# A change to a kernel

A Trainium2 kernel in Tile. Each change is traced through the code before it is run; then its result is given, and at the end why.

## The inputs

From the reference program:

~~~python
D_MODEL = 1024
BATCH = 1
SEQ = 512
DEPTH = 1
N_MEM = 256
GRID_W = 64
HY_W = 512
NA_HEADS = 8
NA_HEAD_DIM = 64
NA_W = NA_HEADS * NA_HEAD_DIM
NA_WIN_ROWS = 8
NA_WIN_COLS = 16
SC_W = 512
XA_HEADS = 4
XA_HEAD_DIM = D_MODEL // XA_HEADS
D_FF = 2816
HY_ORDER = 2
HY_EMB = 33
HY_HIDDEN = 64
HY_FAST_DECAY = 0.3
HY_SLOW_DECAY = 1.5
HY_TARGET = 1e-2
N_BRANCH = 3
EPS = 1e-6
PROJ_W = 3 * HY_W + 3 * NA_W + 3 * SC_W + N_BRANCH * D_MODEL
N_META = 16
BLK = 128
META_BLK = BLK
MLA_HEADS = 6
MLA_Q_RANK = 256
MLA_KV_RANK = 128
MLA_NOPE = 64
MLA_ROPE = 32
MLA_V = 64
ROPE_THETA = 10000.0
DIFF_HEADS = 4
DIFF_QK = 32
DIFF_V = 2 * DIFF_QK
SWA_HEADS = 6
SWA_KV_HEADS = 2
SWA_HD = 64
WINDOW = 128
REL_BUCKETS = 32
REL_MAX_DIST = 128
N_BIAS_HEADS = DIFF_HEADS + SWA_HEADS
D_FF_2 = -(-(8 * D_MODEL) // (3 * 256)) * 256
NEG_INF = -1e30
D_IN = sum(IN_WIDTHS)
IN_OFFSETS = tuple(sum(IN_WIDTHS[:i + 1]) for i in range(len(IN_WIDTHS) - 1))
_drawn_inputs = setup_inputs
def setup_inputs(seed=0):
    out = dict(first_inputs(seed))
    for name, value in second_inputs(seed + 1).items():
        if name != "x":
            out[name + "_2"] = value
    return out
def setup_inputs(seed=0):
    import zlib
    import numpy as np
    out = dict(_drawn_inputs(seed))
    spreads = {}
    factors = {'gate_bias': 8.0,
     'hy_b1': 8.0,
     'hy_b2': 8.0,
     'hy_freq': 8.0,
     'na_rpb': 8.0,
     'attn_norm_2': 8.0,
     'mla_q_norm_2': 8.0,
     'mla_kv_norm_2': 8.0,
     'diff_lambda_2': 64.0,
     'diff_subln_2': 45.752,
     'swa_sinks_2': 8.0,
     'ffn_norm_2': 6.951,
     'final_norm_2': 8.103}
    for name, (base, spread) in spreads.items():
        noise = np.random.default_rng([zlib.crc32(name.encode()), seed]).standard_normal(out[name].shape)
        drawn = base * np.exp(spread * noise) if base else spread * noise
        out[name] = __import__('jax').numpy.asarray(drawn.astype(out[name].dtype))
    for name, factor in factors.items():
        out[name] = (out[name] * factor).astype(out[name].dtype)
    return out
~~~

## The kernel

This version passes the check below. Parts that the changes do not touch are left out, as marked.

~~~python
import math
from contextlib import ExitStack, contextmanager
import numpy as np
import concourse.bass as bass
import concourse.tile as tile
from concourse import mybir
F32 = mybir.dt.float32
F32R = mybir.dt.float32r
I32 = mybir.dt.int32
BF16 = mybir.dt.bfloat16
AF = mybir.ActivationFunctionType
ALU = mybir.AluOpType
# ... lines 13 to 15 left out
L = 512
# ... lines 17 to 20 left out
EPS = 1e-6
NEG = -1e30
NMETA = 16
NKEY = NMETA + L
# ... lines 25 to 27 left out
def _vec_layout():
# ... lines 29 to 32 left out
    at, off = {}, 0
    for name, n in parts:
        at[name] = off
# ... lines 36 to 44 left out
def _constants():
# ... lines 46 to 78 left out
    u = np.arange(NKEY)[None, :]
    n = 400 + p - u
    c["causal"] = np.where(n >= 0, 0.0, NEG).astype(np.float32)
    c["window"] = np.where((n >= 0) & (n < 128), 0.0, NEG).astype(np.float32)[:, 272:528].copy()
    c["ident"] = np.eye(128, dtype=np.float32)
    return c
def prepare(inputs):
# ... lines 86 to 88 left out
    parts = [g["gate_bias"][0], g["hy_short_w"][0], g["sc_conv_w"][0], g["ffn_conv"][0], g["mla_q_norm_2"][0],
             g["mla_kv_norm_2"][0]]
    a["vec"] = np.concatenate([col(v) for v in parts], axis=1)
# ... lines 92 to 115 left out
    sq = np.concatenate([np.concatenate([sq0 + (0 * 3 + i) * 64 + hd, sq0 + (3 + i) * 64 + hd]) for i in range(3)])
    order = np.concatenate([np.arange(kv0, kv0 + 128), np.arange(dk0, dk0 + 256), np.arange(sk0, sk0 + 128),
                            np.arange(q0, q0 + 256), np.arange(dq0, dq0 + 256), sq,
# ... lines 119 to 128 left out
    u = np.arange(NKEY)[None, :]
# ... lines 130 to 136 left out
class Weights:
    def __init__(self, hi, lo):
        self.hi, self.lo = hi, lo
class Build:
# ... lines 141 to 146 left out
    def banks(self, ctx, **kinds):
        self.nbanks = self.tc.tile_pool(name="banks%d" % self.nphase, bufs=1, space=PSUM, reuse_waits="tile")
        self.nphase += 1
        self.psum = ctx.enter_context(self.nbanks)
        self.kinds = {k: (names, n) for names, n in kinds.items() for k in names.split("_")}
    def bank(self, shape, kind):
        names, n = self.kinds[kind]
        return self.psum.tile(shape, F32, tag=names, name="ps_" + kind, bufs=n)
# ... lines 155 to 165 left out
    def vec(self, name, i):
        o = VEC_AT[name] + i
        return self.vecs[:, o:o + 1]
    def copy(self, out, in_, scale=1.0):
        self.nc.scalar.activation(out=out, in_=in_, func=AF.Copy, scale=scale)
    def split(self, hi, lo, src):
        self.nc.scalar.activation(out=hi, in_=src, func=AF.Copy)
        self.nc.vector.tensor_tensor(out=lo, in0=src, in1=hi.bitcast(F32), op=ALU.subtract)
    def use_ring(self, base, more=None):
        self.rings = [(base, 3)] * 3
        self.stages = [(base, 2)] * 2
        if more is not None:
# ... lines 178 to 180 left out
    def wload(self, parts, n):
        nc = self.nc
        pool, bufs = self.stages[self.stage_turn % len(self.stages)]
        self.stage_turn += 1
        st = pool.tile([128, 1024], F32, tag="wst", name="wst", bufs=bufs)
        for src, at, k, m in parts:
            nc.sync.dma_start(out=st[:, at:at + k * m].rearrange("p (k m) -> p k m", k=k), in_=src)
        ring, bufs = self.rings[self.ring_turn % len(self.rings)]
        self.ring_turn += 1
        hi = ring.tile([128, 1024], F32R, tag="whi", name="whi", bufs=bufs)
        lo = ring.tile([128, 1024], F32R, tag="wlo", name="wlo", bufs=bufs)
        nc.scalar.activation(out=hi[:, :n], in_=st[:, :n], func=AF.Copy)
        self.lo_turn += 1
        pooled = self.plan.pop(0) if self.plan else self.lo_turn % 3 == 0
        eng = nc.gpsimd if pooled else nc.vector
        eng.tensor_tensor(out=lo[:, :n], in0=st[:, :n], in1=hi[:, :n].bitcast(F32), op=ALU.subtract)
        return hi, lo
    def wcol(self, w, c0, ncol=128, k0=0, nk=8):
        src = w[k0 * 128:(k0 + nk) * 128, c0:c0 + ncol].rearrange("(k p) n -> p k n", p=128)
        hi, lo = self.wload([(src, 0, nk, ncol)], nk * ncol)
        v = lambda t: t[:, :nk * ncol].rearrange("p (k n) -> p k n", k=nk)
        return Weights(v(hi), v(lo))
    def mm(self, ps, terms, first=True, last=True):
        n = len(terms)
        for i, (ah, al, bh, bl) in enumerate(terms):
            self.nc.tensor.matmul(ps, lhsT=ah, rhs=bh, start=(first and i == 0), stop=False)
# ... lines 207 to 222 stand in the diff
            nc.vector.scalar_tensor_tensor(out=y, in0=w, scalar=1.5, in1=y, op0=ALU.add, op1=ALU.mult)
        return y
    def bcast(self, r, segs):
        nc = self.nc
# ... lines 227 to 240 stand in the diff
            at += s
        at = 0
        for i, s in enumerate(segs):
            ps = self.bank([128, 512], "tr")
            nc.tensor.matmul(ps[:, :s], lhsT=self.ones[:s, :], rhs=dg[:s, at:at + s], start=True, stop=True)
# ... lines 246 to 271 stand in the diff
            nc.vector.memset(ss, 1.0)
            at = 0
            for i, s in enumerate(segs):
                nc.vector.tensor_copy(ss[:s, i:i + 1], ps[:s, i:i + 1])
        else:
            nc.vector.tensor_copy(ss, ps[:, :len(segs)])
        return ss
    def gain_rows(self, pool, i, p=128, tag="gain", bufs=2):
        t = pool.tile([p, D], F32, tag=tag, name=tag, bufs=bufs)
        self.nc.sync.dma_start(out=t, in_=self.A["gains"][i:i + 1, :].to_broadcast([p, D]))
        return t
    def mean_square(self, halves, pin=False):
        nc = self.nc
        p = halves[0].shape[0]
        ss = self.small.tile([p, 2], F32, tag="rowss", name="rowss", bufs=4)
        for c in range(2):
            junk = self.work.tile([p, 512], BF16, tag="junk", name="junk", bufs=1)
            op = nc.scalar.activation(out=junk, in_=halves[c], func=AF.Square, scale=1.0 / 32, accum_out=ss[:, c:c + 1])
            if pin:
                self.tc.keep_in_program_order(op)
        v = self.small.tile([p, 1], F32, tag="rowv", name="rowv", bufs=4)
        nc.vector.scalar_tensor_tensor(out=v, in0=ss[:, 0:1], scalar=EPS, in1=ss[:, 1:2], op0=ALU.add, op1=ALU.add)
        return v
    def row_rstd(self, halves, pin=False):
        nc = self.nc
        v = self.mean_square(halves, pin)
        p = v.shape[0]
        q = self.small.tile([p, 1], F32, tag="rowq", name="rowq", bufs=4)
        nc.scalar.activation(out=q, in_=v, func=AF.Sqrt)
        r = self.small.tile([p, 1], F32, tag="rowr", name="rowr", bufs=4)
        nc.vector.reciprocal(out=r, in_=q)
        w = self.small.tile([p, 1], F32, tag="roww", name="roww", bufs=4)
        nc.vector.scalar_tensor_tensor(out=w, in0=r, scalar=r, in1=v, op0=ALU.mult, op1=ALU.mult)
        nc.vector.tensor_scalar(out=w, in0=w, scalar1=-0.5, scalar2=1.5, op0=ALU.mult, op1=ALU.add)
# ... lines 306 to 311 left out
    def to_features(self, x, gain, h, at, n=128, pin=False):
# ... lines 313 to 316 left out
        for g in range(2):
            t = self.xsp.tile([n, 512], F32, tag="xs", name="xs", bufs=4)
            nc.vector.scalar_tensor_tensor(out=t, in0=xh[g], scalar=r, in1=gain[:n, g * 512:g * 512 + 512], op0=ALU.mult, op1=ALU.mult)
            xs.append(t)
        def finish():
            for g in range(2):
                ps = self.bank([128, 4, n], "tr")
                for i in range(4):
                    nc.tensor.transpose(ps[:, i, :], xs[g][:, i * 128:i * 128 + 128], self.ident[:n, :n])
                self.split(h[0][:, 4 * g:4 * g + 4, at:at + n], h[1][:, 4 * g:4 * g + 4, at:at + n], ps)
        self.pending.append(finish)
# ... lines 328 to 331 left out
        hi = pool.tile([128, KD, n], F32R, tag="hhi", name="hhi", bufs=1)
        lo = pool.tile([128, KD, n], F32R, tag="hlo", name="hlo", bufs=1)
        return hi, lo
    def by_k(self, h, c0=0, c1=512):
        return [(h[0][:, k, c0:c1], h[1][:, k, c0:c1]) for k in range(KD)]
    def wrow(self, w, k):
        return self.wload([(w[k * 128:k * 128 + 128, :].rearrange("p (k n) -> p k n", k=1), 0, 1, D)], D)
    def down(self, w, src, groups, y, fresh, done=None):
        nc = self.nc
        for gi, ks in enumerate(groups):
            ws = [self.wrow(w, k) for k in ks]
            if done is not None and gi == len(groups) - 1:
                self.table(AF.Sqrt)
            for t in range(4):
                sl = slice(t * 128, t * 128 + 128)
                for c in range(2):
                    cs = slice(c * 512, c * 512 + 512)
                    ps = self.bank([128, 512], "acc")
                    self.mm(ps, [(src[k][0][:, sl], src[k][1][:, sl], ws[i][0][:, cs], ws[i][1][:, cs]) for i, k in enumerate(ks)])
                    if gi == 0 and fresh:
                        self.copy(y[t][:, cs], ps)
                    else:
                        nc.vector.tensor_tensor(out=y[t][:, cs], in0=y[t][:, cs], in1=ps, op=ALU.add)
                if done is not None and gi == len(groups) - 1:
                    self.flush(1)
                    done(t)
    def down8(self, w, src, ks, done, keep=4, kinds=("acc",) * 4, first=(), by_bank=False, normed=True):
        ps = [[None, None] for _ in range(4)]
        ks = list(ks)
        def part(t, k, wk, c):
            sl = slice(t * 128, t * 128 + 128)
            cs = slice(c * 512, c * 512 + 512)
            if k == ks[0]:
                ps[t][c] = self.bank([128, 512], kinds[t])
            self.mm(ps[t][c], [(src[k][0][:, sl], src[k][1][:, sl], wk[0][:, cs], wk[1][:, cs])], k == ks[0], k == ks[-1])
        for i, k in enumerate(ks[:-keep]):
# ... lines 368 to 374 left out
        for t in range(4):
            order = [(k, wk, c) for k, wk in zip(ks[-keep:], ws) for c in range(2)]
            for i, (k, wk, c) in enumerate(sorted(order, key=lambda o: o[2]) if by_bank else order):
# ... lines 378 to 382 left out
    def post_norm(self, x, y, gain, banks=True):
        nc = self.nc
        yg = []
        for c in range(2):
            t = self.work.tile([128, 512], F32, tag="yg", name="yg", bufs=2)
            if banks:
                self.copy(t, y[c])
            nc.gpsimd.tensor_tensor(out=t, in0=t if banks else y[c], in1=gain[:, c * 512:c * 512 + 512], op=ALU.mult)
            yg.append(t)
        r = self.row_rstd(y)
        for t, xc in zip(yg, self.halves(x)):
            nc.vector.scalar_tensor_tensor(out=xc, in0=t, scalar=r, in1=xc, op0=ALU.mult, op1=ALU.add)
    def proj(self, w, h):
        ps = self.bank([128, 512], "acc")
        self.mm(ps, [(w.hi[:, k, :], w.lo[:, k, :], h[k][0], h[k][1]) for k in range(len(h))])
        return ps
    def projs(self, ws, h):
        pss = [self.bank([128, 512], "acc") for _ in ws]
        for c in range(2):
            sl = slice(c * 256, c * 256 + 256)
# ... lines 403 to 412 left out
    def setup(self, ctx):
        tc, nc, A = self.tc, self.nc, self.A
        self.cpool = ctx.enter_context(tc.tile_pool(name="cpool", bufs=1))
        self.small = ctx.enter_context(tc.tile_pool(name="small", bufs=2))
# ... lines 417 to 420 left out
        self.ones = self.cpool.tile([128, 128], F32, name="ones")
# ... lines 422 to 429 left out
    def sin_of(self, out, ps, b, fr):
# ... lines 431 to 437 left out
        c1 = 6.28125
# ... lines 439 to 465 left out
        ps = self.bank([128, 512], "dft")
        nc.tensor.matmul(ps, lhsT=w1, rhs=zc, start=True, stop=True)
        s1 = hy.tile([128, 512], F32, tag="s2", name="s1", bufs=2)
        self.sin_of(s1, ps, cols[:, 2:3], cols[:, 0:1])
        ps = self.bank([128, 512], "dft")
        nc.tensor.matmul(ps, lhsT=w2, rhs=s1[0:64, :], start=True, stop=True)
# ... lines 472 to 534 left out
    def long_conv(self, z, ks):
        nc = self.nc
        vt = []
        for par in range(2):
# ... lines 539 to 541 left out
            for k in range(2):
                for ct in range(2):
                    src = z[ct].rearrange("p (t two) -> p two t", two=2)[:, par, k * 128:k * 128 + 128]
# ... lines 545 to 590 left out
    def hyena_proj(self, part, half, cts=(0, 1)):
        ms = [part * 4 + half * 2 + ct for ct in cts]
        return [self.hyena_conv(self.proj(self.wcol(self.A["w_in"], m * 128), self.h), m) for m in ms]
    def hyena_first(self):
        ms = (0, 1, 4)
# ... lines 596 to 631 left out
    def na_pair(self, hp):
# ... lines 633 to 637 left out
        for e in range(2):
            r, o = slice(64 * e, 64 * e + 64), slice(64 - 64 * e, 128 - 64 * e)
            src = grid[0][r].rearrange("p r (i c) -> p i r c", c=16)
# ... lines 641 to 653 left out
        for g in range(2):
            ps = self.bank([128, 4, 128], "tr")
            for i in range(4):
                w, ch = divmod(g * 4 + i, 2)
# ... lines 658 to 663 left out
        po = self.bank([128, 8, 64], "o")
# ... lines 665 to 694 left out
        ps = self.bank([128, 4, 128], "tr")
# ... lines 696 to 711 left out
        ps = self.proj(self.wcol(self.A["w_in"], 4608 + b * 1024 + m * 128), self.h)
        th = self.work.tile([128, 512], F32, tag="th", name="th", bufs=2)
        nc.scalar.activation(out=th, in_=ps, func=AF.Tanh, scale=0.5, bias=self.halfgb[:, b * 8 + m:b * 8 + m + 1])
        ps = self.proj(self.wcol(self.A["w_branch"][b], m * 128, 128, 0, 4), y)
# ... lines 716 to 718 left out
    def branch(self, b, ys, acc, out=None, mpool=None):
        nc = self.nc
        for m in range(8):
            t = self.gated(b, m, ys)
            if acc[m] is None:
                acc[m] = self.macc.tile([128, 512], F32, tag="macc", name="macc", bufs=8)
# ... lines 725 to 733 left out
    def mem_rows(self, pool):
        nc, A = self.nc, self.A
        gain = self.gain_rows(self.work, G_MEM, bufs=1)
# ... lines 737 to 744 left out
    def mem_kv(self, kv, mt):
        nc, A = self.nc, self.A
        keys = []
        for d in range(KD):
            wt = self.wcol(A["xa_wkv"], d * 128)
# ... lines 750 to 753 left out
            self.split(hi, lo, ps)
            keys.append((hi, lo))
# ... lines 756 to 758 left out
        for n in range(2):
            ps = [self.bank([128, 512], "acc") for _ in range(2)]
            for q in range(4):
                src = A["xa_wkv"][q * 256:q * 256 + 256, 1024 + n * 512:1536 + n * 512].rearrange("(k p) n -> p k n", p=128)
                wh, wl = self.wload([(src, 0, 2, 512)], 1024)
                for kt in range(2):
                    sl = slice(kt * 128, kt * 128 + 128)
                    self.mm(ps[kt], [(mt[2 * q + k][0][:, sl], mt[2 * q + k][1][:, sl], wh[:, k * 512:k * 512 + 512],
                                      wl[:, k * 512:k * 512 + 512]) for k in range(2)], q == 0, q == 3)
            for kt in range(2):
                hi = kv.tile([128, 512], F32R, tag="vv", name="vvh", bufs=8)
                lo = kv.tile([128, 512], F32R, tag="vv", name="vvl", bufs=8)
                self.split(hi, lo, ps[kt])
                vals[kt][n] = (hi, lo)
        return keys, vals
    def cross_q(self, h, pool):
        nc = self.nc
        out = []
        for m in range(KD):
            ps = self.proj(self.wcol(self.A["xa_wq"], m * 128), h)
            hi = pool.tile([128, 512], F32R, tag="xq", name="xqh", bufs=16)
            lo = pool.tile([128, 512], F32R, tag="xq", name="xql", bufs=16)
            self.copy(hi, ps, scale=0.0625)
            nc.vector.scalar_tensor_tensor(out=lo, in0=ps, scalar=0.0625, in1=hi.bitcast(F32), op0=ALU.mult, op1=ALU.subtract)
            out.append((hi, lo))
            self.marks.append(self.tc.cur_priority)
# ... lines 785 to 791 left out
    def cross_head(self, hd, q, keys, vals, pool):
# ... lines 793 to 796 left out
        for j in range(4):
            sl = slice(j * 128, j * 128 + 128)
            ps = self.bank([128, 256], "sc")
            self.mm(ps, [(q[2 * hd + k][0][:, sl], q[2 * hd + k][1][:, sl], *keys[2 * hd + k]) for k in range(2)])
            ng = self.small.tile([128, 1], F32, tag="xng", name="xng", bufs=4)
            sm = self.small.tile([128, 1], F32, tag="xsm", name="xsm", bufs=4)
# ... lines 803 to 805 left out
            rc = self.small.tile([128, 1], F32, tag="xrc", name="xrc", bufs=4)
            nc.vector.reciprocal(out=rc, in_=sm)
            nc.vector.tensor_scalar(out=p, in0=p, scalar1=rc, scalar2=None, op0=ALU.mult)
            ps_.append(p)
        pts = []
        for kt in range(2):
            tp = self.bank([128, 4, 128], "sc")
# ... lines 813 to 816 left out
            self.split(hi, lo, tp.rearrange("p a b -> p (a b)"))
            pts.append((hi, lo))
        for dt in range(2):
            ps = self.bank([128, 512], "sc")
# ... lines 821 to 825 left out
            self.split(hi, lo, ps)
            out.append((hi, lo))
        return out
    def ffn_up(self, h, pool, conv, js):
        nc, A = self.nc, self.A
        out = {}
        def conv_part(ps, c):
            u = self.work.tile([128, 512], F32, tag="fu", name="fu", bufs=4)
            self.conv3(u, ps, *[self.vec("ffn_conv", i * 44 + c) for i in range(3)])
# ... lines 835 to 839 left out
        def act(j, psg, psv):
# ... lines 841 to 850 left out
            self.split(hi, lo, g)
# ... lines 852 to 857 left out
            js = js[2:]
        for j in js:
            act(j, lambda: self.proj(weights(j, 0), h), lambda: self.proj(weights(j, 1), h))
        return out
    def rope(self, out, src, cos, sin):
        nc = self.nc
        n = src.shape[1]
        sw = self.work.tile([128, NKEY], F32, tag="rp", name="rpw", bufs=2)[:, :n]
        nc.vector.stream_shuffle(out=sw, in_=src, mask=[(i + 16) % 32 for i in range(32)])
        nc.vector.tensor_tensor(out=sw, in0=sw, in1=sin, op=ALU.mult)
        nc.vector.tensor_tensor(out=src, in0=src, in1=cos, op=ALU.mult)
        nc.vector.tensor_tensor(out=out, in0=src, in1=sw, op=ALU.add)
    def both_halves(self, jobs):
        for c in range(2):
            sl = slice(c * 264, c * 264 + 264)
            self.flush(2 - 2 * c)
            for terms, evac in jobs:
                ps = self.bank([128, 264], "acc")
                self.mm(ps, [(a, b, x[:, sl], y[:, sl]) for a, b, x, y in terms])
                evac(ps, sl)
    def key_job(self, hn2, c0, t):
        wt = self.wcol(self.A["w_in_2"], c0)
        hn = self.by_k(hn2, 0, NKEY)
        return ([(wt.hi[:, k, :], wt.lo[:, k, :], *hn[k]) for k in range(KD)], lambda ps, sl: self.copy(t[:, sl], ps))
    def block2_keys(self, hn2, pool):
# ... lines 883 to 916 stand in the diff
        q, k = [], []
        for g in range(4):
            q.append(st("dq")[:, 0:512])
            k.append(st("dk"))
        wt = self.wcol(A["w_in_2"], 768 + hp * 128)
        wk = self.wcol(A["w_in_2"], 128 + hp * 128)
        hn = self.by_k(hn2, 0, NKEY)
        sc = 32 ** -0.5
        def evac(ps, sl):
            for g in range(4):
# ... lines 927 to 933 stand in the diff
            r = ps[32 * g:32 * g + 32]
            self.copy(q[g][0:32], r, scale=sc)
# ... lines 936 to 944 stand in the diff
            out.append(t)
        return out
    def block2_values(self, hn2, w, v2, vm, js):
        nc = self.nc
        def turn(i, vt):
            ps = self.bank([128, 4, 128], "tr")
            for b in range(4):
                nc.tensor.transpose(ps[:, b, :], vt[:, NMETA + 128 * b:NMETA + 128 * b + 128], self.ident)
            nc.vector.tensor_copy(v2[:, :, i * 128:i * 128 + 128], ps)
            ps = self.bank([128, 128], "tr")
            nc.tensor.transpose(ps[:NMETA], vt[:, 0:NMETA], self.ident)
            self.copy(vm[:, i * 128:i * 128 + 128], ps[:NMETA])
        late = []
        for i in js:
            vt = w.tile([128, NKEY], F32, tag="rp", name="vt", bufs=2)
            self.both_halves([self.key_job(hn2, 1536 + 128 * i, vt)])
            for f in late:
                f()
            late = [lambda i=i, vt=vt: turn(i, vt)]
        for f in late:
# ... lines 965 to 982 stand in the diff
            s = max(0, NMETA + 128 * (b - 1))
# ... lines 984 to 1006 stand in the diff
                self.copy(qh[h][64:96, :], u[r:r + 32, :], scale=sc)
        return qh, kh, v1, vm
    def meta_values(self, at, v, cols, tag, bufs=1):
        nc = self.nc
        n = len(cols)
        t = at.tile([16 * n, 64 * n], F32, tag=tag, name="vm", bufs=bufs)
        nc.gpsimd.memset(t, 0.0)
        for i, c in enumerate(cols):
            nc.sync.dma_start(out=t[16 * i:16 * i + 16, 64 * i:64 * i + 64], in_=v[:, c:c + 64])
        return t
    def scores(self, lhsT, k, n, bias, ng, col, s):
        nc = self.nc
        if n <= 512:
            ps = self.bank([128, 512], "sc")
            nc.tensor.matmul(ps[:, :n], lhsT=lhsT, rhs=k[:, :n], start=True, stop=True)
            nc.vector.tensor_tensor_reduce(out=s[:, :n], in0=ps[:, :n], in1=bias, scale=-1.0, scalar=3.0e38,
                                           op0=ALU.add, op1=ALU.min, accum_out=ng[:, col:col + 1])
            return
        g = self.small.tile([128, 2], F32, tag="ng2", name="ng2", bufs=4)
        for c in range(2):
            sl = slice(c * 264, c * 264 + 264)
            ps = self.bank([128, 512], "sc")
            nc.tensor.matmul(ps[:, :264], lhsT=lhsT, rhs=k[:, sl], start=True, stop=True)
            nc.vector.tensor_tensor_reduce(out=s[:, sl], in0=ps[:, :264], in1=bias[:, sl], scale=-1.0, scalar=3.0e38,
                                           op0=ALU.add, op1=ALU.min, accum_out=g[:, c:c + 1])
        nc.vector.tensor_tensor(out=ng[:, col:col + 1], in0=g[:, 0:1], in1=g[:, 1:2], op=ALU.min)
    def expo(self, s, n, ng, sm):
        self.nc.scalar.activation(out=s[:, :n], in_=s[:, :n], func=AF.Exp, scale=-1.0, bias=ng, accum_out=sm)
    def pv(self, po, p, cols, vals, first):
        nc = self.nc
        n = len(cols)
        tp = self.bank([128, 4, 128], "tr")
        for i, c in enumerate(cols):
# ... lines 1040 to 1044 left out
        else:
            self.copy(pt[:, :n], tp[:, :n])
        for i in range(n):
            nc.tensor.matmul(po, lhsT=pt[:, i, :], rhs=vals[i], start=(first and i == 0), stop=False, skip_group_check=True)
    def pv_meta(self, po, pm, heads, vm):
        nc = self.nc
        n = 16 * heads
        tp = self.bank([128, 128], "tr")
# ... lines 1053 to 1055 left out
        nc.tensor.matmul(po, lhsT=pt, rhs=vm, start=False, stop=True, skip_group_check=True)
    def block2_tables(self, at):
# ... lines 1058 to 1060 left out
        self.causal = at.tile([128, NKEY], F32, tag="causal", name="causal", bufs=1)
        nc.sync.dma_start(out=self.causal, in_=A["causal"])
        window = w.tile([128, NKEY], F32, tag="rp", name="window", bufs=2)[:, :256]
        nc.sync.dma_start(out=window, in_=A["window"])
        self.sbias = at.tile([128, 6, 272], F32, tag="sbias", name="sbias", bufs=1)
        self.smeta = at.tile([128, 6, 64], F32, tag="smeta", name="smeta", bufs=1)
# ... lines 1067 to 1069 left out
        nc.gpsimd.tensor_tensor(out=self.sbias[:, :, 16:272], in0=self.sbias[:, :, 16:272],
                                in1=window.unsqueeze(1).to_broadcast([128, 6, 256]), op=ALU.add)
        self.sinks = at.tile([128, 6], F32, tag="sinks", name="sinks", bufs=1)
        nc.sync.dma_start(out=self.sinks, in_=A["sinks"])
        self.nsinks = at.tile([128, 6], F32, tag="nsinks", name="nsinks", bufs=1)
        nc.vector.tensor_scalar(out=self.nsinks, in0=self.sinks, scalar1=-1.0, scalar2=None, op0=ALU.mult)
        self.subg = at.tile([128, 64], F32, tag="subg", name="subg", bufs=1)
        nc.sync.dma_start(out=self.subg, in_=A["subln"])
        nc.vector.tensor_scalar(out=self.subg, in0=self.subg, scalar1=1.0 - 0.2, scalar2=None, op0=ALU.mult)
    def diff_head(self, h, q, k, v2, vm, y):
        nc = self.nc
        w = self.work
        bias = w.tile([128, NKEY], F32, tag="db", name="dbias", bufs=2)
        nc.sync.dma_start(out=bias, in_=self.A["t5"][:, h, :])
        nc.gpsimd.tensor_tensor(out=bias, in0=bias, in1=self.causal, op=ALU.add)
        po = self.bank([128, 4, 64], "po")
        pm = w.tile([128, 4, 16], F32, tag="pmd", name="pmd", bufs=2)
        ng = self.small.tile([128, 8], F32, tag="ngd", name="ngd")
        sm = self.small.tile([128, 8], F32, tag="smd", name="smd")
        rs = self.small.tile([128, 8], F32, tag="rsd", name="rsd")
        for at, J in enumerate(self.JD):
            n = NMETA + 128 * (J + 1)
            u0 = 384 - 128 * J
            qs = slice(128 * J, 128 * J + 128)
            xcols = [NMETA + 128 * b for b in range(J + 1)]
            two = []
            for c in range(2):
                g = 2 * (h % 2) + c
                i = 2 * J + c
                s = w.tile([128, NKEY], F32, tag="s2", name="s2", bufs=6)
                self.scores(q[g][:, qs], k[g], n, bias[:, u0:], ng, i, s)
                self.expo(s, n, ng[:, i:i + 1], sm[:, i:i + 1])
                two.append(s)
            nc.vector.reciprocal(out=rs[:, 2 * J:2 * J + 2], in_=sm[:, 2 * J:2 * J + 2])
            wt = self.small.tile([128, 1], F32, tag="lw", name="lw", bufs=4)
            nc.vector.scalar_tensor_tensor(out=wt, in0=rs[:, 2 * J + 1:2 * J + 2], scalar=self.lamt,
                                           in1=sm[:, 2 * J:2 * J + 1], op0=ALU.mult, op1=ALU.mult)
            nc.vector.scalar_tensor_tensor(out=two[0][:, :n], in0=two[1][:, :n], scalar=wt, in1=two[0][:, :n], op0=ALU.mult, op1=ALU.add)
            nc.gpsimd.tensor_copy(pm[:, J, :], two[0][:, 0:16])
            self.pv(po[:, J, :], two[0], xcols, [v2[:, b, 64 * h:64 * h + 64] for b in range(J + 1)], at == 0)
        self.pv_meta(po.rearrange("p a b -> p (a b)"), pm, 4, vm)
        od = w.tile([128, 4, 64], F32, tag="od", name="od", bufs=2)
        nc.vector.tensor_tensor(out=od, in0=po, in1=rs.rearrange("p (a b) -> p a b", b=2)[:, :, 0:1].to_broadcast([128, 4, 64]), op=ALU.mult)
        sqd = w.tile([128, 4, 64], F32, tag="od", name="sqd", bufs=2)
        nc.vector.tensor_tensor(out=sqd, in0=od, in1=od, op=ALU.mult)
        ssd = self.small.tile([128, 4], F32, tag="ssd", name="ssd")
        nc.vector.tensor_reduce(out=ssd, in_=sqd, axis=AX.X, op=ALU.add)
        rn = self.rsqrt(ssd, 4, 1.0 / 64)
# ... lines 1118 to 1121 left out
    def diff_out(self, hp, y, yT):
        ps = self.bank([128, 4, 128], "tr")
        for J in range(4):
            self.nc.tensor.transpose(ps[:, J, :], y[:, J, :], self.ident)
        ps = ps.rearrange("p a b -> p (a b)")
        self.split(yT[0][:, 3 + hp, 0:512], yT[1][:, 3 + hp, 0:512], ps)
    def window_block(self, J, sq, sk, v2, vm3, yT):
        nc = self.nc
        w = self.work
        n = NMETA + 128 * (J + 1)
        u0 = 384 - 128 * J
        qs = slice(128 * J, 128 * J + 128)
        xcols = [NMETA + 128 * b for b in range(J + 1)]
        y = w.tile([128, 512], F32, tag="y2", name="y2", bufs=3)[:, :384]
        nc.gpsimd.tensor_copy(self.sbias[:, :, 0:16], self.smeta[:, :, 16 * J:16 * J + 16])
        po = self.bank([128, 6, 64], "po")
# ... lines 1138 to 1140 left out
        ss = [w.tile([128, NKEY], F32, tag="s2", name="s3", bufs=6)[:, :272] for _ in range(6)]
# ... lines 1142 to 1180 left out
    def latent_block(self, J, qh, kh, v1, vm1, yT):
# ... lines 1182 to 1187 left out
        y = w.tile([128, 512], F32, tag="y2", name="y2", bufs=3)[:, :384]
        po = self.bank([128, 6, 64], "po")
# ... lines 1190 to 1205 left out
        ps = self.bank([128, nk, 128], "tr")
# ... lines 1207 to 1223 left out
    def run(self):
        tc, nc, A = self.tc, self.nc, self.A
        opened = [0]
        def pool(c, name, side="left"):
            opened[0] += 1
            return c.enter_context(tc.tile_pool(name="%s_%d" % (name, opened[0]), bufs=2, side=side, reuse_waits="tile"))
        def rows_to_h(x, gain, h, at=0):
            return lambda t: self.to_features(x[t], gain, h, at + t * 128)
        with ExitStack() as ctx:
# ... lines 1233 to 1237 left out
            with ExitStack() as c1:
                hp = pool(c1, "h1")
# ... lines 1240 to 1244 left out
                with ExitStack() as c2:
                    self.banks(c2, acc=3, tr=2, dft=3)
                    with ExitStack() as c3:
                        self.work = self.xsp = pool(c3, "w0")
                        xs = []
                        gain = None
                        for t in range(4):
                            xr = self.work.tile([128, D], F32, tag="xrow", name="xrow", bufs=4)
                            nc.sync.dma_start(out=xr, in_=A["x"][t * 128:(t + 1) * 128, :])
                            xs.append(xr)
                            if t == 0:
                                gain = self.gain_rows(self.work, 0, bufs=1)
                        for t in range(4):
                            self.to_features(xs[t], gain, h2, t * 128)
# ... lines 1259 to 1266 left out
                with ExitStack() as c2:
# ... lines 1268 to 1270 left out
                    self.banks(c2, acc=3, tr=2, sc=2, o=1)
                    acc = [None] * 8
                    with ExitStack() as c3:
# ... lines 1274 to 1278 left out
                        self.branch(0, ya, acc)
                        self.branch(2, yc, acc)
# ... lines 1281 to 1288 left out
                    self.branch(1, yb, acc, merged, mp)
# ... lines 1290 to 1293 left out
            with ExitStack() as c2:
                self.banks(c2, acc_tr=8)
# ... lines 1296 to 1300 left out
                for t in range(4):
                    xr = xp.tile([128, D], F32, tag="x", name="x", bufs=4)
                    nc.sync.dma_start(out=xr, in_=A["x"][t * 128:(t + 1) * 128, :])
                    x.append(xr)
                h2 = self.new_h(hp, NKEY)
# ... lines 1306 to 1319 left out
            with ExitStack() as c2:
                self.banks(c2, acc_tr=4, sc=4)
# ... lines 1322 to 1324 left out
                h2 = self.new_h(hp, NKEY)
# ... lines 1326 to 1329 left out
                self.down8(A["xa_wo"], o, range(8), done, kinds=("acc", "acc", "sc", "sc"))
# ... lines 1331 to 1336 left out
            with ExitStack() as c2:
                ap = pool(c2, "a", "right")
                self.banks(c2, acc_tr=8)
                self.work = pool(c2, "w5")
                hk = self.by_k(h2)
                y = [self.work.tile([128, D], F32, tag="ysum", name="ysum", bufs=4) for _ in range(4)]
                def keep(t, ps):
                    for c in range(2):
                        self.copy(y[t][:, c * 512:c * 512 + 512], ps[c])
                a = self.ffn_up(hk, ap, True, range(11))
                self.down8(A["ffn_down"], a, range(11), keep, normed=False)
                a = self.ffn_up(hk, ap, True, range(11, NF))
                g1, g2 = self.gain_rows(self.work, 5), self.gain_rows(self.work, G_ATTN2)
                hn = self.new_h(hp, NKEY)
                meta = [self.work.tile([NMETA, 512], F32, tag="yg", name="meta", bufs=2) for _ in range(2)]
                for c in range(2):
                    nc.sync.dma_start(out=meta[c], in_=A["meta"][:, c * 512:c * 512 + 512])
                self.to_features(meta, g2, hn, 0, NMETA, True)
                def done(t, ps):
                    yh = self.halves(y[t])
                    for c in range(2):
                        nc.vector.tensor_tensor(out=yh[c], in0=yh[c], in1=ps[c], op=ALU.add)
                    self.post_norm(x[t], yh, g1, False)
                    self.to_features(x[t], g2, hn, NMETA + t * 128)
                self.down8(A["ffn_down"], a, range(11, NF), done)
                self.plan = [True] * 4
                keys = self.block2_keys(hn, kp)
                self.table(AF.Exp)
            cx.close()
# ... lines 1366 to 1378 stand in the diff
                self.block2_tables(w)
                vm2 = [self.meta_values(w, vmt, [64 * h] * 4, "vm2", 2) for h in range(2)]
# ... lines 1381 to 1391 stand in the diff
                with self.from_mark(m0, 1000):
                    for h in range(2):
                        self.diff_head(h, *pairs[0], v2, vm2[h], ys[0])
                with self.from_mark(m1, 1000):
                    for h in range(2, 4):
                        self.diff_head(h, *pairs[1], v2, vm2[h], ys[1])
                for hp in range(2):
                    self.diff_out(hp, ys[hp], yT)
                m1 = mark()
                qh, kh, v1, vmt = self.latent_heads(w)
                vm1 = self.meta_values(w, vmt, [64 * h for h in range(6)], "vm1")
                self.down(A["w_out_2"], src, [(3, 4)], x, False)
                with self.from_mark(m1, 1000):
                    for J in range(4):
                        self.window_block(J, sq, sk, v2, vm3, yT)
                m2 = mark()
                self.down(A["w_out_2"], src, [(5, 6, 7)], x, False)
                with self.from_mark(m2, 1000):
                    for J in range(4):
                        self.latent_block(J, qh, kh, v1, vm1, yT)
            ck.close()
            with ExitStack() as c1:
                ch = ExitStack()
                self.use_ring(base, pool(ch, "ring", "right"))
                self.xsp = pool(ch, "h5", "right")
                h5 = self.new_h(self.xsp)
                with ExitStack() as c2:
                    self.banks(c2, acc=5, tr=3)
                    self.work = pool(c2, "w8")
                    g = self.gain_rows(self.work, G_FFN2)
                    self.down(A["w_out_2"], src, [(0, 1, 2)], x, False, rows_to_h(x, g, h5))
# ... lines 1423 to 1425 left out
                self.banks(c1, acc_tr=8)
                ap = pool(c1, "a2")
                self.work = pool(c1, "w9")
                hk = self.by_k(h5)
                g = self.gain_rows(self.work, G_FINAL, bufs=1)
                def add(t, ps):
                    for xc, p in zip(self.halves(x[t]), ps):
                        nc.vector.tensor_tensor(out=xc, in0=xc, in1=p, op=ALU.add)
                def done(t, ps):
                    add(t, ps)
                    xh = self.halves(x[t])
                    r = self.row_rstd(xh)
                    for c in range(2):
                        cs = slice(c * 512, c * 512 + 512)
                        o = self.work.tile([128, 512], F32, tag="orow", name="orow", bufs=4)
                        nc.vector.scalar_tensor_tensor(out=o, in0=xh[c], scalar=r, in1=g[:, cs], op0=ALU.mult, op1=ALU.mult)
                        nc.sync.dma_start(out=self.out[t * 128:t * 128 + 128, cs], in_=o)
                a = self.ffn_up(hk, ap, False, range(11))
                self.down8(A["w_down_2"], a, range(11), add, normed=False)
                a = self.ffn_up(hk, ap, False, range(11, NF))
                self.down8(A["w_down_2"], a, range(11, NF), done, by_bank=True)
                ch.close()
_INS = ["vec", "gains", "x", "mem", "w_in", "w_branch", "w_out", "xa_wq", "xa_wkv", "xa_wo", "ffn_up", "ffn_down", "hy_w1",
# ... lines 1449 to 1451 left out
def kernel(**inputs):
# ... lines 1453 to 1457 left out
    for name in _INS:
        a = host[name]
        arrays[f"in_{name}_dram"] = a
        aps[name] = nc.dram_tensor(f"in_{name}_dram", a.shape, mybir.dt.from_np(a.dtype), kind="ExternalInput").ap()
    out = nc.dram_tensor("out_0_dram", (1, L, D), F32, kind="ExternalOutput").ap()
# ... lines 1463 to 1466 left out
~~~

## The check

Each version is built for the chip and then run in the instruction-level simulator with its race detector on. The run must end, and the outputs must be finite and agree with the reference within bounds. A version can fail by a data race, a semaphore race, a deadlock, NaN or inf, wrong values, a read of memory that it has not written, or a refusal by the build. The simulator fills memory that was never written with NaN and refuses most reads of bytes that still belong to an earlier tile. Tile gives a tile its slot at its first write; tiles of one tag take their slots in the order in which the code first writes them, while other ready work may be reordered; a deadlock over slots is found when the kernel is built.

## Change 1, to the kernel above

~~~diff
--- before.py
+++ after.py
@@ -207,16 +207,16 @@
             self.nc.tensor.matmul(ps, lhsT=ah, rhs=bl, start=False, stop=False)
         for i, (ah, al, bh, bl) in enumerate(terms):
             self.nc.tensor.matmul(ps, lhsT=al, rhs=bh, start=False, stop=(last and i == n - 1))
-    def rsqrt(self, ss, n, scale, eps=EPS):
+    def rsqrt(self, ss, n, scale, eps=EPS, tag="rs"):
         nc = self.nc
         p = ss.shape[0]
-        v = self.small.tile([p, n], F32, tag="rs_v", name="rs_v")
+        v = self.small.tile([p, n], F32, tag=tag + "_v", name="rs_v")
         nc.vector.tensor_scalar(out=v, in0=ss, scalar1=scale, scalar2=eps, op0=ALU.mult, op1=ALU.add)
-        i = self.small.tile([p, n], I32, tag="rs_i", name="rs_i")
+        i = self.small.tile([p, n], I32, tag=tag + "_i", name="rs_i")
         nc.vector.tensor_scalar(out=i, in0=v.bitcast(I32), scalar1=1, scalar2=None, op0=ALU.logical_shift_right)
-        y = self.small.tile([p, n], F32, tag="rs_y", name="rs_y")
+        y = self.small.tile([p, n], F32, tag=tag + "_y", name="rs_y")
         nc.vector.tensor_scalar(out=y.bitcast(I32), in0=i, scalar1=-1.0, scalar2=float(0x5F3759DF), op0=ALU.mult, op1=ALU.add)
-        w = self.small.tile([p, n], F32, tag="rs_w", name="rs_w")
+        w = self.small.tile([p, n], F32, tag=tag + "_w", name="rs_w")
         for _ in range(3):
             nc.vector.tensor_tensor(out=w, in0=y, in1=y, op=ALU.mult)
             nc.vector.scalar_tensor_tensor(out=w, in0=w, scalar=-0.5, in1=v, op0=ALU.mult, op1=ALU.mult)
@@ -227,14 +227,14 @@
         ntok = sum(segs)
         out = self.work.tile([128, NKEY], F32, tag="kq", name="rb", bufs=12)[:, :ntok]
         if len(segs) == 4:
-            dg = self.work.tile([128, NKEY], F32, tag="kq", name="dg", bufs=12)[:, :512].rearrange("p (a b) -> p a b", b=128)
+            dg = self.work.tile([128, 4, 128], F32, tag="y2", name="dg", bufs=3)
             nc.vector.tensor_tensor(out=dg, in0=self.ident.unsqueeze(1).to_broadcast([128, 4, 128]),
                                     in1=r.unsqueeze(2).to_broadcast([128, 4, 128]), op=ALU.mult)
             ps = self.bank([128, 512], "tr")
             nc.tensor.matmul(ps, lhsT=self.ones, rhs=dg.rearrange("p a b -> p (a b)"), start=True, stop=True)
             self.copy(out, ps)
             return out
-        dg = self.work.tile([128, NKEY], F32, tag="kq", name="dgm", bufs=12)[:, :ntok]
+        dg = self.work.tile([128, NKEY], F32, tag="db", name="dgm", bufs=2)[:, :ntok]
         at = 0
         for i, s in enumerate(segs):
             nc.vector.tensor_scalar(out=dg[:s, at:at + s], in0=self.ident[:s, :s], scalar1=r[:s, i:i + 1], scalar2=None, op0=ALU.mult)
@@ -246,26 +246,13 @@
             self.copy(out[:, at:at + s], ps[:, :s])
             at += s
         return out
-    def token_sums(self, tiles, segs=(128,) * 4):
-        nc = self.nc
-        ntok = sum(segs)
-        acc = None
-        for t in tiles:
-            sq = self.work.tile([128, NKEY], F32, tag="kq", name="sq", bufs=12)[:, :ntok]
-            nc.scalar.activation(out=sq, in_=t, func=AF.Square)
-            if acc is None:
-                acc = sq
-                continue
-            new = self.work.tile([128, NKEY], F32, tag="kq", name="acc", bufs=12)[:, :ntok]
-            nc.vector.tensor_tensor(out=new, in0=acc, in1=sq, op=ALU.add)
-            acc = new
-        return self.col_sums(acc, segs)
-    def col_sums(self, acc, segs=(128,) * 4):
+    def col_sums(self, tiles, segs):
         nc = self.nc
         ps = self.bank([128, 512], "tr")
         at = 0
         for i, s in enumerate(segs):
-            nc.tensor.matmul(ps[:s, i:i + 1], lhsT=acc[:, at:at + s], rhs=self.ones[:, 0:1], start=True, stop=True)
+            for j, t in enumerate(tiles):
+                nc.tensor.matmul(ps[:s, i:i + 1], lhsT=t[:, at:at + s], rhs=self.ones[:, 0:1], start=j == 0, stop=j == len(tiles) - 1)
             at += s
         ss = self.small.tile([128, len(segs)], F32, tag="ss", name="ss")
         if min(segs) < 128:
@@ -883,34 +870,36 @@
         ts = [pool.tile([128, NKEY], F32, tag="k2", name="k2", bufs=3) for _ in range(3)]
         self.both_halves([self.key_job(hn2, c0, t) for c0, t in zip((384, 0, 1408), ts)])
         return ts
-    def block2_latents(self, hn2, w, ckv, kr):
+    def gained(self, src, gain, w):
+        n = src.shape[1]
+        hi, lo = (w.tile([128, NKEY], F32R, tag="lat", name="lat", bufs=6)[:, :n] for _ in range(2))
+        self.nc.scalar.activation(out=hi, in_=src, func=AF.Copy, scale=gain)
+        self.nc.vector.scalar_tensor_tensor(out=lo, in0=src, scalar=gain, in1=hi.bitcast(F32), op0=ALU.mult, op1=ALU.subtract)
+        return hi, lo
+    def block2_latents(self, hn2, w, ckv):
         nc, A = self.nc, self.A
-        seg = (NMETA, 128, 128, 128, 128)
-        kq = lambda name: w.tile([128, NKEY], F32, tag="kq", name=name, bufs=12)
         self.cos = w.tile([128, NKEY], F32, tag="cos", name="cos", bufs=1)
         self.sin = w.tile([128, NKEY], F32, tag="sin", name="sin", bufs=1)
         nc.sync.dma_start(out=self.cos, in_=A["cosr"])
         nc.sync.dma_start(out=self.sin, in_=A["sinr"])
-        cq = []
+        self.cq, self.cqsq = [], []
         for m in range(2):
             ps = self.proj(self.wcol(A["w_in_2"], 512 + m * 128), self.by_k(hn2, NMETA, NKEY))
-            t = kq("cq")[:, :512]
-            self.copy(t, ps)
-            cq.append(t)
-        rbk = self.bcast(self.rsqrt(self.token_sums([ckv], seg), 5, 1.0 / 128), seg)
-        rbq = self.bcast(self.rsqrt(self.token_sums(cq), 4, 1.0 / 256), (128,) * 4)
+            self.cq.append(self.gained(ps, self.vec("mla_q_norm_2", m), w))
+            sq = w.tile([128, 512], F32, tag="y2", name="sq", bufs=3)
+            nc.scalar.activation(out=sq, in_=ps, func=AF.Square)
+            self.cqsq.append(sq)
+        self.ckv = self.gained(ckv, self.vec("mla_kv_norm_2", 0), w)
+    def latents_norm(self, w, ckv, kr):
+        nc = self.nc
+        seg = (NMETA, 128, 128, 128, 128)
+        sq = w.tile([128, NKEY], F32, tag="db", name="sq", bufs=2)
+        nc.scalar.activation(out=sq, in_=ckv, func=AF.Square)
+        self.rk = self.rsqrt(self.col_sums([sq], seg), 5, 1.0 / 128, tag="rl")
+        self.rbk = self.bcast(self.rk, seg)
+        self.rbq = self.bcast(self.rsqrt(self.col_sums(self.cqsq, (128,) * 4), 4, 1.0 / 256, tag="rl"), (128,) * 4)
         self.krot = w.tile([128, NKEY], F32, tag="krot", name="krot", bufs=1)
         self.rope(self.krot, kr, self.cos, self.sin)
-        nc.vector.scalar_tensor_tensor(out=ckv, in0=ckv, scalar=self.vec("mla_kv_norm_2", 0), in1=rbk, op0=ALU.mult, op1=ALU.mult)
-        lat = lambda name: w.tile([128, NKEY], F32R, tag="lat", name=name, bufs=6)
-        self.ckvn = lat("ckvh"), lat("ckvl")
-        self.split(*self.ckvn, ckv)
-        self.cqn = []
-        for m in range(2):
-            nc.vector.scalar_tensor_tensor(out=cq[m], in0=cq[m], scalar=self.vec("mla_q_norm_2", m), in1=rbq, op0=ALU.mult, op1=ALU.mult)
-            hi, lo = lat("cqnh")[:, :512], lat("cqnl")[:, :512]
-            self.split(hi, lo, cq[m])
-            self.cqn.append((hi, lo))
     def diff_pair(self, hn2, w, hp):
         nc, A = self.nc, self.A
         st = lambda name: w.tile([128, NKEY], F32R, tag="kq", name=name, bufs=12)[0:96, :]
@@ -927,7 +916,7 @@
                 r = ps[32 * g:32 * g + 32]
                 self.copy(k[g][0:32, sl], r)
                 nc.vector.tensor_tensor(out=k[g][64:96, sl], in0=r, in1=k[g][0:32, sl].bitcast(F32), op=ALU.subtract)
-                nc.gpsimd.tensor_copy(k[g][32:64, sl], k[g][0:32, sl].bitcast(F32))
+                self.copy(k[g][32:64, sl], r)
         self.both_halves([([(wk.hi[:, i, :], wk.lo[:, i, :], *hn[i]) for i in range(KD)], evac)])
         ps = self.proj(wt, self.by_k(hn2, NMETA, NKEY))
         for g in range(4):
@@ -936,9 +925,9 @@
             nc.vector.scalar_tensor_tensor(out=q[g][32:64], in0=r, scalar=sc, in1=q[g][0:32].bitcast(F32), op0=ALU.mult, op1=ALU.subtract)
             nc.gpsimd.tensor_copy(q[g][64:96], q[g][0:32].bitcast(F32))
         return q, k
-    def block2_queries(self, hn2, w):
+    def block2_queries(self, hn2, w, ms):
         out = []
-        for m in range(3):
+        for m in ms:
             ps = self.proj(self.wcol(self.A["w_in_2"], 1024 + m * 128), self.by_k(hn2, NMETA, NKEY))
             t = w.tile([128, 512], F32, tag="q2", name="q2", bufs=3)
             self.copy(t, ps, scale=0.125)
@@ -965,18 +954,9 @@
             f()
     def latent_heads(self, w):
         nc, A = self.nc, self.A
-        ch, cl = self.ckvn
+        ch, cl = self.ckv
         kq = lambda name: w.tile([128, NKEY], F32, tag="kq", name=name, bufs=12)
         wt = self.wcol(A["mla_w_kvb_2"], 0, 768, 0, 1)
-        kh = [kq("kh") for _ in range(6)]
-        for i in range(3):
-            cs = slice(i * 128, i * 128 + 128)
-            def evac(ps, sl, i=i):
-                self.copy(kh[2 * i][0:64, sl], ps[0:64, :])
-                nc.vector.tensor_copy(kh[2 * i + 1][0:64, sl], ps[64:128, :])
-            self.both_halves([([(wt.hi[:, 0, cs], wt.lo[:, 0, cs], ch, cl)], evac)])
-        for h in range(6):
-            nc.gpsimd.tensor_copy(kh[h][64:96, :], self.krot[64:96, :])
         v1 = w.tile([128, 4, 384], F32, tag="v1", name="v1", bufs=1)
         vm = w.tile([NMETA, 384], F32, tag="vmt", name="vmt", bufs=2)
         for b in range(5):
@@ -984,23 +964,34 @@
             ps = self.bank([128, 384], "acc")
             self.mm(ps, [(ch[:, s:s + 128], cl[:, s:s + 128], wt.hi[:, 0, 384:768], wt.lo[:, 0, 384:768])])
             if b:
-                self.copy(v1[:, b - 1, :], ps)
+                nc.scalar.activation(out=v1[:, b - 1, :], in_=ps, func=AF.Copy, scale=self.rk[:, b:b + 1])
             else:
-                self.copy(vm, ps[:NMETA])
+                nc.scalar.activation(out=vm, in_=ps[:NMETA], func=AF.Copy, scale=self.rk[:NMETA, 0:1])
+        kh = [kq("kh") for _ in range(6)]
+        for i in range(3):
+            cs = slice(i * 128, i * 128 + 128)
+            def evac(ps, sl, i=i):
+                for e in range(2):
+                    r = slice(64 * e, 64 * e + 64)
+                    nc.vector.tensor_tensor(out=kh[2 * i + e][0:64, sl], in0=ps[r], in1=self.rbk[r, sl], op=ALU.mult)
+            self.both_halves([([(wt.hi[:, 0, cs], wt.lo[:, 0, cs], ch, cl)], evac)])
+        for h in range(6):
+            nc.gpsimd.tensor_copy(kh[h][64:96, :], self.krot[64:96, :])
         qh = [kq("qh")[:, :512] for _ in range(6)]
         sc = 96 ** -0.5
         wt = self.wcol(A["mla_w_qb_2"], 0, 384, 0, 2)
         for i in range(3):
             cs = slice(i * 128, i * 128 + 128)
-            ps = self.proj(Weights(wt.hi[:, :, cs], wt.lo[:, :, cs]), self.cqn)
-            self.copy(qh[2 * i][0:64, :], ps[0:64, :], scale=sc)
-            self.copy(qh[2 * i + 1][0:64, :], ps[64:128, :], scale=sc)
+            ps = self.proj(Weights(wt.hi[:, :, cs], wt.lo[:, :, cs]), self.cq)
+            for e in range(2):
+                r = slice(64 * e, 64 * e + 64)
+                nc.vector.scalar_tensor_tensor(out=qh[2 * i + e][0:64, :], in0=ps[r], scalar=sc, in1=self.rbq[r], op0=ALU.mult, op1=ALU.mult)
         wt = self.wcol(A["mla_w_qb_2"], 384, 256, 0, 2)
         for i in range(2):
             cs = slice(i * 128, i * 128 + 128)
-            ps = self.proj(Weights(wt.hi[:, :, cs], wt.lo[:, :, cs]), self.cqn)
+            ps = self.proj(Weights(wt.hi[:, :, cs], wt.lo[:, :, cs]), self.cq)
             u = w.tile([128, NKEY], F32, tag="rp", name="rq", bufs=2)[:, :512]
-            self.copy(u, ps)
+            nc.vector.tensor_tensor(out=u, in0=ps, in1=self.rbq, op=ALU.mult)
             self.rope(u, u, self.cos[:, NMETA:], self.sin[:, NMETA:])
             for h in range(4 * i, min(4 * i + 4, 6)):
                 r = 32 * (h % 4)
@@ -1366,13 +1357,14 @@
             for k in range(4):
                 self.dump("x3_%d" % k, x[k])
             with ExitStack() as c1:
-                self.banks(c1, acc=2, sc=3, tr=2, po=1)
+                self.banks(c1, acc=3, sc=2, tr=2, po=1)
                 w = self.work = pool(c1, "w6")
                 self.use_ring(base)
                 mark = lambda: self.tc.cur_priority
                 sk, ckv, kr = keys
-                self.block2_latents(hn, w, ckv, kr)
+                self.block2_latents(hn, w, ckv)
                 pairs = [self.diff_pair(hn, w, 0)]
+                self.latents_norm(w, ckv, kr)
                 v2 = w.tile([128, 4, 384], F32, tag="v2", name="v2", bufs=1)
                 vmt = w.tile([NMETA, 384], F32, tag="vmt", name="vmt", bufs=2)
                 self.block2_values(hn, w, v2, vmt, (0, 1))
@@ -1381,11 +1373,12 @@
                 m0 = mark()
                 ys = [w.tile([128, 4, 128], F32, tag="y2", name="yd", bufs=3) for _ in range(2)]
                 self.JD = (3, 0, 1, 2)
+                self.block2_values(hn, w, v2, vmt, (2,))
+                sq = self.block2_queries(hn, w, range(0))
                 pairs.append(self.diff_pair(hn, w, 1))
                 vm2 += [self.meta_values(w, vmt, [64 * h] * 4, "vm2", 2) for h in range(2, 4)]
                 m1 = mark()
-                self.block2_values(hn, w, v2, vmt, (2,))
-                sq = self.block2_queries(hn, w)
+                sq += self.block2_queries(hn, w, range(0, 3))
                 vm3 = self.meta_values(w, vmt, [256 + 64 * (h // 3) for h in range(6)], "vm3")
                 yT = self.new_h(hp, NKEY)
                 src = self.by_k(yT)
~~~

### Trace

1. Hunks in order.
 - `rsqrt`: gains a `tag` prefix, so its four `small` tags become `rs_*` or `rl_*`.
 - `bcast`: the four-segment `dg` moves from `kq` to `y2` (3 slots) and `dgm` moves to `db` (2 slots). The result `rb` stays in `kq` (12 slots).
 - `token_sums` goes. `col_sums` now accumulates over several tiles in PSUM columns of a `tr` bank.
 - `gained` is new: two `lat` tiles (6 slots), with a per-partition gain.
 - `block2_latents` stores un-normed `self.cq`, `self.cqsq` (`y2`) and `self.ckv`. `latents_norm` makes `self.rk`, `self.rbk`, `self.rbq` and `krot`.
 - `diff_pair`: the copy into `k[g][32:64]` goes from GpSimd to ScalarE, reading PSUM.
 - `block2_queries` takes `ms`.
 - `latent_heads`: values come first, scaled by `self.rk`; `kh` is multiplied by `rbk`; `qh` and `u` are multiplied by `rbq`.
 - `run`: banks become acc 3, sc 2, tr 2, po 1. The order of calls changes.

2. Banks: 3+2+2+1 = 8, and PSUM has 8 banks. Every kind used in this phase (acc, sc, tr, po) is still declared, so space is not refused here.

3. `col_sums`: is a partial sum lost when a later column starts? For segment i, j runs 0..1 with `start=j == 0` and `stop` on the last tile, and only then does column i+1 start. A `first_mm` clears bits over the bank, but column i is already complete and its data stays. The Trainium skill's PSUM page says only bits are cleared, not data. For the key case there is one tile, with start and stop together. With `min(segs)` = 16, `ss` is memset to 1.0 before the partial copies, so rows 16..127 of column 0 are defined. Closed by `nc.vector.memset(ss, 1.0)`.

4. `self.rk` outlives its call; is its slot overwritten? It is the `rl_y` tile of the first call; the query call takes the second `rl_y`. If `small`'s default `bufs=2` applies, both fit. `diff_head` calls `rsqrt` under `rs_*`, so it does not compete. For `rk[:, b:b+1]`, block b≥1 starts at token 16+128(b-1), which is segment b, and b=0 uses rows 0..15 of column 0. The indices match.

5. Algebra: K and V are linear in the latent. The per-token factor multiplies columns in `kh` (`rbk[r, sl]`) and rows in `v1` (`rk`), and the gain was applied on the contraction partitions. `rbq` likewise covers 512 query tokens, and `sc` appears once. `rope` is linear per token, so scaling `u` first is right. Values agree on paper.

6. Operands: `in0=ps[r]` with `in1=self.rbk[r, sl]` has one PSUM and one SBUF input, both starting at partition 64 for e=1, so VectorE has a single PSUM input. `self.copy(k[g][32:64, sl], r)` is ScalarE reading PSUM, replacing a GpSimd copy of SBUF, and it rounds to F32R as the first copy does. `scale=gain` is a `[128,1]` pointer operand, which ACTIVATE takes.

7. `lat`: two pairs for `cq` and one for `ckv` make 6 tiles in 6 slots. `gained(ps, ...)` has n=512, `gained(ckv, ...)` has n=528.

8. `y2`, 3 slots: sq(0), sq(1), then `dg`. The two squares are last read by `col_sums(self.cqsq, ...)`, which precedes the `dg` multiply. Then `ys[0]` and `ys[1]` take the released squares' slots. No cycle. `db`, 2 slots: `sq`, `dgm`, then each `dbias` after those are read. Closed too.

9. `kq` has 12 slots. First writes in code order:
 - pair 0: 8 tiles (`k[0..3]`, `q[0..3]`), slots 1–8.
 - `rbk` and `rbq` from `latents_norm`: slots 9 and 10. Both are read again only in `latent_heads`.
 - pair 1: 8 tiles. Two slots are free and six must come from pair 0. Heads 0 and 1 release all eight, and neither needs pair 1. They come later in the code but under `from_mark(m0, 1000)`. Before the change pair 1 also had to wait, for four slots. This wait can be satisfied.

10. `latent_heads` on the same tag. After pairs 0 and 1 are released by their heads, the long-lived tiles are `rbk` and `rbq`. `kh` is six tiles, so live = 2 + 6 = 8. After the third `both_halves`, every read of `rbk` is done: live = `kh`×6 + `rbq` = 7. Five slots are left for `qh`, which needs six.

11. Running the `qh` loop: i=0 writes `qh[0]` and `qh[1]` (9 live). i=1 writes `qh[2]` and `qh[3]` (11). i=2, e=0 writes `qh[4]` (12, full). i=2, e=1 is
 `nc.vector.scalar_tensor_tensor(out=qh[2 * i + e][0:64, :], in0=ps[r], scalar=sc, in1=self.rbq[r], ...)`
 and it needs a thirteenth slot for `qh[5]`.

12. Can something free one first? `rbq` cannot be released before this same instruction, because it is a reader: `in1=self.rbq[r]`. Running the later `u` multiplies earlier does not help, since this reader remains. Could `copy(qh[h][64:96, :], ...)` be the first write of `qh[5]` instead? It would need the same slot, with `rbq` still unread by the 0:64 write.

13. Could a `kh` or `qh` tile be released early? Their consumers are the four `latent_block` calls over J, each handed all of `qh` and `kh`; the body of that function is partly left out. Its `po = self.bank([128, 6, 64], "po")` covers six heads in the single `po` bank. The block after the first cannot take that bank until the first block's six heads are finished, and those include head 5, hence `qh[5]`. Each `kh[h]` and `qh[h]` is held until later blocks have used it. So they all wait on `qh[5]`.

14. Did the old code avoid this? There `rb` tiles were consumed inside `block2_latents` and gone before `kh` and `qh`, giving 6+6 = 12, exactly `bufs=12`. The change keeps `rbq` alive across the same twelve, making 13. The count does not depend on timing: even with all of pairs 0 and 1 released, thirteen tiles must coexist.

15. Remaining places. `block2_queries(hn, w, range(0))` returns an empty list and `sq +=` then adds three, in 3 `q2` slots. `block2_values(..., (2,))` moves before pair 1, while `v2` and `vmt` already exist. `hn` is still alive. None adds a fault.

16. Weighing: sums, bit flags, indices and operands close. The `kq` shortage is certain on every schedule: the first write of `qh[5]` waits for a slot that only its own completion can release. Such a cycle over slots is found when the kernel is built, before any simulation of values. The forecast is a deadlock.

Verdict before the run: it deadlocks (chance of passing: 4 in 100).

### Result

The version deadlocked.

~~~text
DeadlockException: Deadlock detected!
Tile qh_11464 (needed by I-11497, InstTensorScalarPtr from kernel.py::988) is waiting for a slot of tag 'kq' of pool 'w6_23' (bufs=12); all of that tag's slots are held by kh_11411, kh_11412, kh_11413, kh_11414, kh_11415, kh_11416, qh_11459, qh_11460, qh_11461, qh_11462, qh_11463, rb_10295.
Tile wst_12863 (needed by I-12864, InstDMACopy from kernel.py::187) is waiting for a slot of tag 'wst' (without tag= or offset=, a tile's tag is its name) of pool 'ring_1' (bufs=2); all of that tag's slots are held by wst_12845, wst_12851.
If the tiles on a line above must be live at the same time, raise bufs= for their tag or give some of them another tag.
  line 1456, in kernel: with tile.TileContext(nc) as tc:
~~~

## Trying a fix

Steps 11 and 12 found this: `qh_11464` is `qh[5]`, and the twelve `kq` holders are six `kh`, five `qh` and `rb_10295`, the `rbq` tile. The `wst` line is likely downstream. A repair must keep `rbq` off `kq`; `y2` has room without new space.

~~~diff
--- before.py
+++ after.py
@@ -226,5 +226,6 @@
         nc = self.nc
         ntok = sum(segs)
-        out = self.work.tile([128, NKEY], F32, tag="kq", name="rb", bufs=12)[:, :ntok]
+        tag, bufs = ("y2", 3) if len(segs) == 4 else ("kq", 12)
+        out = self.work.tile([128, ntok], F32, tag=tag, name="rb", bufs=bufs)
         if len(segs) == 4:
             dg = self.work.tile([128, 4, 128], F32, tag="y2", name="dg", bufs=3)
~~~

`rbk` stays in `kq` but is last read before `qh` fills up, so the peak is 6 + 6 = 12. In `y2`, `rbq` takes a finished square's slot, and `ys[0]` and `ys[1]` take the other two; the window blocks reuse theirs after `diff_out`. No slot grows, since `rbq` is 512 wide. The risk is a cycle through the tighter `y2`, or a fault the deadlock hid; neither shows in the printed lines. Chance of passing: 86 in 100.

The patched version passed the check.

The run confirms that with `rbq` in `y2` the kernel builds and its values agree; the patched version was not run on a chip. This cures the fault. Its cost is in slots: `rbq` holds one of three `y2` slots until the multiplies into `u` are done, so two remain for `ys` and the window blocks' `y`. Raising `bufs` of `kq` to 13 would also make room for the thirteen tiles, if space allows, which the printed lines do not show. So the sentence that a repair must keep `rbq` off `kq` was too strict.

## Why change 1 failed

The deciding rule, from the message and the check: all tiles that must be live together have to fit their tag's slots, and an instruction that waits for a slot cannot release a tile that it reads itself. Before the change the norm read its `rb` tiles inside `block2_latents`, so none of them was live beside the `kh` and `qh` tiles.

On a chip. The build stops while the instructions are being ordered, so no program exists and nothing reaches a chip.

The trace in hindsight. The forecast of a deadlock was right, and so was the cause. Steps 10 to 12 decided it.

Step 16 is too narrow: "a slot that only its own completion can release". `rbq` has two further readers after that write, the `in1=self.rbq` multiplies into `u`, so its release needs those as well. The cycle stands.

Step 13 rested partly on left-out lines of `latent_block`. The message confirms that all `kh` and the first five `qh` were still held, and the single `rb` fits step 10, by which `rbk` has been released. The values in step 5 are supported by the patched version, which keeps that algebra.

To carry over. When a change defers the last read of a tile past later allocations of the same tag, count the tiles live at the worst first write against `bufs`, and include any operand that the waiting instruction itself reads.
